# A change to a kernel

A Trainium2 kernel in Tile. Each change is traced through the code before it is run; then its result is given, and at the end why.

## The inputs

From the reference program:

~~~python
D_MODEL = 1024
BATCH = 1
SEQ = 256
DEPTH = 2
RMS_EPS = 1e-6
MIX_W = D_MODEL
A_HEADS = 4
A_HEAD_K = 128
A_HEAD_V = MIX_W // 2 // A_HEADS
A_KW = A_HEADS * A_HEAD_K
A_W = A_HEADS * A_HEAD_V
HGRN_CHUNK = 64
B_GROUPS = 4
B_W = MIX_W // 2
B_GROUP_DIM = B_W // B_GROUPS
GMLP_CHUNK = 128
EVEN_IN = 2 * A_KW + 2 * A_W + 2 * B_W
C_HEADS = 4
Q_LORA = 256
KV_LORA = 128
C_NOPE = 128
C_ROPE = 64
C_QK = C_NOPE + C_ROPE
C_V = MIX_W // 2 // C_HEADS
C_W = C_HEADS * C_V
ROPE_THETA = 10000.0
ATTN_Q_BLOCK = 128
D_HEADS = 4
D_HEAD_DIM = MIX_W // 2 // D_HEADS
D_W = D_HEADS * D_HEAD_DIM
MOBA_BLOCK = 256
MOBA_TOPK = 3
MOBA_Q_CHUNK = 64
ODD_IN = Q_LORA + KV_LORA + C_ROPE + 3 * D_W
PEER_HEADS = 8
PEER_N_KEYS = 128
PEER_N_EXPERTS = PEER_N_KEYS * PEER_N_KEYS
PEER_TOPK = 16
PEER_HALF = 128
PEER_QDIM = 2 * PEER_HALF
PEER_CHUNK = 128
GRID_W = 64
CTX_LEN = 256
N_MOD = 9
D_FF = 2816
A_HEADS_2 = 8
A_KV_HEADS = 2
A_HEAD_DIM = 64
WINDOW = 128
BLOCK = WINDOW
B_HEADS = 4
def setup_inputs(seed=0):
    out = dict(first_inputs(seed))
    for name, value in second_inputs(seed + 1).items():
        if name != "x":
            out[name + "_2"] = value
    return out
def setup_inputs(seed=0):
    import zlib
    import numpy as np
    out = dict(_drawn_inputs(seed))
    spreads = {}
    factors = {'l1_mla_cq_norm': 3.58,
     'l1_mla_q_norm': 3.876,
     'l1_mla_k_norm': 3.538,
     'l1_moba_q_norm': 4.386,
     'l1_moba_k_norm': 3.733,
     'b_mod_2': 5.022,
     'norm_g_2': 2.901,
     'w_a2_f_2': 3.355,
     'b_a_f_2': 8.0,
     'w_a2_b_2': 4.105,
     'b_a_b_2': 8.0,
     'sink_2': 64.0,
     'gla_g_2': 8.0,
     'pool_scale_2': 2.729}
    for name, (base, spread) in spreads.items():
        noise = np.random.default_rng([zlib.crc32(name.encode()), seed]).standard_normal(out[name].shape)
        drawn = base * np.exp(spread * noise) if base else spread * noise
        out[name] = jnp.asarray(drawn.astype(out[name].dtype))
    for name, factor in factors.items():
        out[name] = (out[name] * factor).astype(out[name].dtype)
    return out
~~~

## The kernel

This version passes the check below. Parts that the changes do not touch are left out, as marked.

~~~python
from contextlib import ExitStack, contextmanager
import numpy as np
import concourse.bass as bass
import concourse.tile as tile
from concourse import mybir
from concourse._compat import with_exitstack
F32 = mybir.dt.float32
F32R = mybir.dt.float32r
I32 = mybir.dt.int32
U32 = mybir.dt.uint32
AF = mybir.ActivationFunctionType
OP = mybir.AluOpType
AX = mybir.AxisListType
PSUM = bass.MemoryType.PSUM
T = 256
NDC = 8
EPS = 1e-6
NEG = -1.0e30
N_STORE = 40
N_LAG = 16
N_PARK = 3
N_MOD = 32
M_0 = 48
M_1 = 8
PAT_1 = "gggv"
PAT_0 = "gv"
M_BUFS = 3
N_ACT = 7
OH = 3
AB = 3
AHEAD = 0
LEAD_I = 6
LEAD_O = 1
LOW_R = 2000000
LOW_V = 0
N_REC = 6
PAT_F = "v"
X_DMA = 4
F_RAW = 3
F_BUFS = 3
PAT_R = "v"
PAT_G = "v"
NF = 22
CAND = [(0, 1, 16, 0), (1, 2, 8, 16), (2, 4, 5, 24), (4, 8, 3, 34), (8, 16, 1, 46)]
NCAND = 54
VEC = {}
_o = 0
for _n, _k in [
    ("l0_norm_mix", 8), ("l0_norm_ffn", 8), ("l1_norm_mix", 8), ("l1_norm_ffn", 8),
    ("lb", 12), ("hgrn_g", 4), ("gmlp_g", 4), ("cq_g", 2), ("ckv_g", 1),
    ("mla_q_g", 2), ("mla_k_g", 2), ("moba_q_g", 1), ("moba_k_g", 1),
    ("b_mod0", 72), ("b_mod1", 72), ("norm_g0", 24), ("norm_g1", 24),
    ("b_a", 4), ("gla_g", 1), ("pool_scale", 8), ("final_g", 8), ("cond", 16), ("sink", 8),
]:
    VEC[_n] = (_o, _k)
    _o += _k
NVEC = _o
class Stream:
    def __init__(self, n, ctx, name, bufs, lo_bufs):
        self.n = n
        self.raw_p = ctx.enter_context(n.tc.tile_pool(name=name + "raw", bufs=bufs))
        self.hi_p = ctx.enter_context(n.tc.tile_pool(name=name + "hi", bufs=lo_bufs))
        self.lo_p = ctx.enter_context(n.tc.tile_pool(name=name + "lo", bufs=lo_bufs))
        self.pattern = "v"
        self.count = self.lead = 0
    def raw(self, ap):
        raw = self.raw_p.tile([128, 1024], F32, tag="raw", name="raw")
        k = 1
        for s in ap.shape[1:]:
            k *= s
        dst = raw[:, 0:k]
        if len(ap.shape) == 3:
            dst = dst.rearrange("p (a b) -> p a b", a=ap.shape[1])
        self.n.nc.sync.dma_start(out=dst, in_=ap)
        return raw, k
    def unit(self, ap):
        nc = self.n.nc
        raw, k = self.raw(ap)
        hi = self.hi_p.tile([128, 1024], F32R, tag="whi", name="whi")
        low = self.lo_p.tile([128, 1024], F32R, tag="wlo", name="wlo")
        nc.scalar.copy(hi[:, 0:k], raw[:, 0:k])
        by_pool = self.count < self.lead or self.pattern[self.count % len(self.pattern)] == "g"
        eng = nc.gpsimd if by_pool else nc.vector
        self.count += 1
        eng.tensor_tensor(out=low[:, 0:k], in0=raw[:, 0:k], in1=hi.bitcast(F32)[:, 0:k], op=OP.subtract)
        return hi, low
class Net:
    def __init__(self, ctx, tc, d):
        self.ctx, self.tc, self.nc, self.d = ctx, tc, tc.nc, d
        nc = self.nc
        pool = lambda name, bufs, **k: ctx.enter_context(tc.tile_pool(name=name, bufs=bufs, **k))
        self.cp = pool("const", 1)
        self.main = Stream(self, ctx, "w", 3, 3)
        self.xn_p = None
        self.ps, self.bufs, self.rotation, self.turn = None, {}, [], 0
        self.x = self.cp.tile([128, NDC, T], F32, name="x")
        self.vec = self.cp.tile([128, NVEC], F32, name="vec")
        self.ident = self.cp.tile([128, 128], F32, name="ident")
        self.ones = self.cp.tile([128, 128], F32, name="ones")
        self.iota = self.cp.tile([128, 128], F32, name="iota")
        self.eps = self.cp.tile([128, 1], F32, name="eps")
# ... lines 102 to 107 left out
        nc.vector.memset(self.eps, EPS)
        self.stream = self.main
    def v(self, name):
        o, n = VEC[name]
        return self.vec[:, o:o + n]
    def const(self, name, pool, shape, dtype=F32):
        t = pool.tile(shape, dtype, name=name)
        self.nc.sync.dma_start(out=t, in_=self.d[name])
        return t
    @contextmanager
    def low(self, offset=1000000):
        p = self.tc.cur_priority
        self.tc.cur_priority = p + offset
        yield
        self.tc.cur_priority = p
    @contextmanager
    def using(self, **kw):
        old = {k: getattr(self, k) for k in kw}
        for k, v in kw.items():
            setattr(self, k, v)
        yield
        for k, v in old.items():
            setattr(self, k, v)
    @contextmanager
    def psum(self, **bufs):
        with self.tc.tile_pool(name="ps", bufs=1, space=PSUM, reuse_waits="tile") as ps:
            self.ps, self.bufs, self.turn = ps, bufs, 0
            self.rotation = [t for t in bufs if t not in ("ac", "fl")]
            yield
    def unit(self, ap):
        return self.stream.unit(ap)
    def split(self, y, hi, lo):
        self.nc.scalar.copy(hi, y)
        self.nc.vector.tensor_tensor(out=lo, in0=y, in1=hi.bitcast(F32), op=OP.subtract)
    def mm3(self, out, w, x, first, last):
        mm = self.nc.tensor.matmul
        mm(out, w[0], x[0], start=first, stop=False, skip_group_check=True)
        mm(out, w[0], x[1], start=False, stop=False, skip_group_check=True)
        mm(out, w[1], x[0], start=False, stop=last, skip_group_check=True)
    def proj_t(self, out, w, xn, nk=NDC, first=True, width=128, base=0):
        for k in range(nk):
            s = slice(base + k * width, base + k * width + 128)
            self.mm3(out, (w[0][:, s], w[1][:, s]), (xn[0][:, k], xn[1][:, k]), first and k == 0, k == nk - 1)
    def proj_joined(self, out, w, xn):
        mm = self.nc.tensor.matmul
        for k in range(NDC):
            s = slice(k * 128, (k + 1) * 128)
            mm(out, w[0][:, s], xn[0][:, k].rearrange("p a t -> p (a t)"), start=k == 0, stop=False,
               skip_group_check=True)
            mm(out[:, 0:T], w[1][:, s], xn[1][:, k], start=False, stop=k == NDC - 1, skip_group_check=True)
    def proj_tok(self, ap, xn, out):
        for kh in range(2):
            w = self.unit(ap[kh])
            for k in range(4):
                s = slice(k * 256, (k + 1) * 256)
                for tt in range(2):
                    ts = slice(tt * 128, (tt + 1) * 128)
                    kk = kh * 4 + k
                    self.mm3(out[:, tt], (xn[0][:, kk, ts], xn[1][:, kk, ts]), (w[0][:, s], w[1][:, s]),
                             kk == 0 and tt == 0, kk == 7)
    def bank(self, name="mm", tag=None):
        if tag is None:
            tag = self.rotation[self.turn % len(self.rotation)]
            self.turn += 1
        return self.ps.tile([128, 512], F32, tag=tag, name=name, bufs=self.bufs[tag])
    def accs(self):
        return [self.bank(f"acc{i}", "ac").rearrange("p (c t) -> p c t", c=2) for i in range(4)]
    def up(self, acc, w, h, first, last):
        for dc in range(NDC):
            s = slice(dc * 128, (dc + 1) * 128)
            self.mm3(acc[dc // 2][:, dc % 2], (w[0][:, s], w[1][:, s]), h, first and dc % 2 == 0, last)
    def residual(self, x, acc, gate=None):
        nc = self.nc
        for dc in range(NDC):
            if gate is None:
                nc.vector.tensor_tensor(out=x[:, dc], in0=acc[dc // 2][:, dc % 2], in1=x[:, dc], op=OP.add)
            else:
                nc.vector.scalar_tensor_tensor(out=x[:, dc], in0=acc[dc // 2][:, dc % 2], scalar=gate[:, dc:dc + 1],
                                               in1=x[:, dc], op0=OP.mult, op1=OP.add)
    def rstd(self, ps, out, n):
        nc = self.nc
        nc.scalar.activation(out=out, in_=ps, func=AF.Sqrt, scale=1.0 / n, bias=self.eps[0:out.shape[0]])
        nc.vector.reciprocal(out=out, in_=out)
    def norm_stat(self, x, nr):
        nc = self.nc
        ps = self.bank("nps")[:, 0:T]
        for dc in range(NDC):
            sq = nr.tile([128, T], F32, tag="sq", name="sq", bufs=2)
            nc.scalar.activation(out=sq, in_=x[:, dc], func=AF.Square)
            nc.tensor.matmul(ps, self.ones, sq, start=dc == 0, stop=dc == NDC - 1)
        r = nr.tile([128, T], F32, tag="rstd", name="rstd", bufs=1)
        self.rstd(ps, r, 1024)
        return r
    def pair(self, pool, width):
        return [(pool or self.xn_p).tile([128, NDC, width], F32R, tag="xn" + e, name="xn" + e) for e in "hl"]
# ... lines 203 to 216 left out
    def columns(self, r, pool):
        tp = self.bank("rc")
        for tt in range(2):
            self.nc.tensor.transpose(tp[:, tt * 128:(tt + 1) * 128], r[:, tt * 128:(tt + 1) * 128], self.ident)
        c = pool.tile([128, 2], F32, tag="rcol", name="rcol")
        self.nc.vector.tensor_copy(out=c, in_=tp[:, 0:T:128])
        return c
    def norm(self, x, gain, shift=None, pool=None, nr=None, r=None, joined=False):
        nc = self.nc
        with ExitStack() as st:
            nr = nr or st.enter_context(self.tc.tile_pool(name="nr", bufs=1, reuse_waits="tile"))
            r = self.norm_stat(x, nr) if r is None else r
            if joined:
                both = (pool or self.xn_p).tile([128, NDC, 2, T], F32R, tag="xnj", name="xnj")
# ... lines 231 to 233 left out
            for dc in range(NDC):
                y = nr.tile([128, T], F32, tag="sq", name="ny", bufs=2)
# ... lines 236 to 245 left out
    def head_rstd(self, pool, sel, squares, n):
        nc = self.nc
        ps = self.bank("hps")[:, 0:T]
# ... lines 249 to 252 left out
        r = pool.tile([128, T], F32, tag="hr", name="hr", bufs=2)
# ... lines 254 to 262 left out
    def scan64(self, out, mask, data):
        self.nc.vector.tensor_tensor_scan(out=out, data0=mask, data1=data, initial=0.0, op0=OP.mult, op1=OP.add)
def hgrn_gmlp(n: Net):
# ... lines 266 to 268 left out
    with ExitStack() as st:
        p = st.enter_context(n.tc.tile_pool(name="m0", bufs=1, reuse_waits="tile"))
        w2 = st.enter_context(n.tc.tile_pool(name="m0w", bufs=2, reuse_waits="tile"))
# ... lines 272 to 280 left out
        lmx = p.tile([128, 4], F32, name="lmx")
        le = p.tile([128, 3, 4], F32, name="le")
        lbv = p.tile([128, 4], F32, name="lbv")
        lbo = p.tile([128, 4], F32, name="lbo")
# ... lines 285 to 294 left out
        kk = p.tile([128, 4, T], F32, name="kk")
        qq = p.tile([128, 4, T], F32, name="qq")
        lf = p.tile([128, 4, T], F32, name="lf")
        bb = p.tile([128, 4, T], F32, name="bb")
# ... lines 299 to 315 left out
        s0 = p.tile([128, 4, T], F32, name="s0")
        s1 = p.tile([128, 4, 128], F32, name="s1")
        def tiles(kt, qt, dst):
            for tau in range(2):
                ts = slice(tau * 128, (tau + 1) * 128)
                ps = n.bank("sps").rearrange("p (h t) -> p h t", h=4)
                for h in range(4):
                    nc.tensor.matmul(ps[:, h], kt[:, h, ts], qt[:, h, ts], start=h == 0, stop=True,
                                     skip_group_check=True)
                dst(tau, ps, s0[:, :, 0:128] if tau == 0 else s1)
        tiles(kk, qq, lambda tau, ps, s: nc.vector.tensor_tensor(
            out=s, in0=ps, in1=n.ident.unsqueeze(1).to_broadcast([128, 4, 128]), op=OP.mult))
        e1 = p.tile([128, 4, T], F32, name="e1")
        e2 = p.tile([128, 4, T], F32, name="e2")
# ... lines 330 to 334 left out
        for li, m in enumerate((1, 2, 4, 8, 16, 32)):
# ... lines 336 to 338 left out
            dd = w2.tile([128, 4, T], F32, tag="dd", name="dd")
# ... lines 340 to 349 left out
        q64 = w2.tile([128, 4, T], F32, tag="dd", name="q64")
        k64 = w2.tile([128, 4, T], F32, tag="dd", name="k64")
# ... lines 352 to 358 left out
        ps = n.bank("sps").rearrange("p (h t) -> p h t", h=4)
# ... lines 360 to 363 left out
        vh = p.tile([128, 2, 512], F32, name="vh")
        vg = p.tile([128, 2, 512], F32, name="vg")
# ... lines 366 to 372 left out
        ss = p.tile([128, 8], F32, name="ss")
        sq = p.tile([128, 2, 512], F32, name="sqg")
# ... lines 375 to 383 left out
        for g in range(4):
# ... lines 385 to 387 left out
            ug = w2.tile([128, T], F32, tag="ug", name="ug")
# ... lines 389 to 394 left out
            y = w2.tile([128, T], F32, tag="y", name="y")
# ... lines 396 to 399 left out
            yh = w2.tile([128, T], F32R, tag="yh", name="yh")
            yl = w2.tile([128, T], F32R, tag="yl", name="yl")
# ... lines 402 to 404 left out
        og = p.tile([128, 4, T], F32, name="og")
# ... lines 406 to 411 left out
        oo = p.tile([128, 4, T], F32, name="oo")
        squares = []
        for h in range(4):
# ... lines 415 to 419 left out
            q = p.tile([128, T], F32, tag="osq", name="osq", bufs=4)
# ... lines 421 to 423 left out
        for h in range(4):
            y = w2.tile([128, T], F32, tag="y", name="y")
# ... lines 426 to 428 left out
            yh = w2.tile([128, T], F32R, tag="yh", name="yh")
            yl = w2.tile([128, T], F32R, tag="yl", name="yl")
# ... lines 431 to 433 left out
def peer(n: Net, layer, mod, mod_upto):
    nc, d = n.nc, n.d
    pre = f"l{layer}_"
    NS = N_STORE
    n.stream.pattern = PAT_R
    with ExitStack() as st:
        sp = st.enter_context(n.tc.tile_pool(name="pk", bufs=1, reuse_waits="tile"))
        it = sp.tile([128, 3, T], F32, name="it")
        ca = sp.tile([128, NS, T], F32, name="ca")
        xn = []
        def down_pair(i, sink):
            b = n.bank("dn", "ac").rearrange("p (u t) -> p u t", u=2)
            for u in range(2):
                w = n.unit(d[pre + "down"][i + u])
                n.proj_t(b[:, u], w, (xn[0][:, :, 0], xn[0][:, :, 1]), first=u == 0)
            sink(b)
        def down(i, sink):
            b = n.bank("dn")
            n.proj_joined(b, n.unit(d[pre + "down"][i]), xn)
            sink(b)
        with ExitStack() as sr:
            r = sr.enter_context(n.tc.tile_pool(name="rt", bufs=1, reuse_waits="tile"))
            r2 = sr.enter_context(n.tc.tile_pool(name="rt2", bufs=2, reuse_waits="tile"))
            xg, rs = n.scaled(n.x, n.v(pre + "norm_ffn"), None, r, r)
            rc = n.columns(rs, r)
            keys = r.tile([128, 16, 128], F32, name="keys")
            nc.sync.dma_start(out=keys, in_=d[pre + "keys"])
            val = r.tile([128, 2, 16, 16], F32, name="val")
            idx = r.tile([128, 2, 16, 16], U32, name="idx")
            idf = r.tile([128, 2, 16, 16], F32, name="idf")
            topv = r.tile([128, 16, 16], F32, name="topv")
            topc = r.tile([128, 16, 16], U32, name="topc")
            def top16(vals, pos, src, tmp):
                nc.vector.max(out=vals[:, 0:8], in_=src)
                nc.vector.max_index(out=pos[:, 0:8], in_max=vals[:, 0:8], in_values=src)
                nc.vector.match_replace(out=tmp, in_to_replace=vals[:, 0:8], in_values=src, imm_value=-3.0e38)
                nc.vector.max(out=vals[:, 8:16], in_=tmp)
                nc.vector.max_index(out=pos[:, 8:16], in_max=vals[:, 8:16], in_values=tmp)
            def score(j, qt):
                sc = n.bank()[:, 0:T].rearrange("p (a e) -> p a e", a=2)
                for tt in range(2):
                    nc.tensor.matmul(sc[:, tt], qt[:, tt * 128:(tt + 1) * 128], keys[:, j], start=tt == 0, stop=True,
                                     skip_group_check=True)
                for tt in range(2):
                    tmp = r2.tile([128, 128], F32, tag="tmp", name="tmp")
                    top16(val[:, tt, j], idx[:, tt, j], sc[:, tt], tmp)
            late = None
            for j in range(16):
# ... lines 482 to 484 left out
                qt = r2.tile([128, T], F32, tag="qt", name="qt")
# ... lines 486 to 493 left out
            cand = r.tile([128, 16, NCAND], F32, name="cand")
# ... lines 495 to 500 left out
            for h in range(16):
                tmp = r2.tile([128, 128], F32, tag="tmp", name="tmp")
                top16(topv[:, h], topc[:, h], cand[:, h], tmp[:, 0:NCAND])
            gt = r.tile([128, 16, 16], F32, name="gt")
            gs = r.tile([128, 16], F32, name="gs")
# ... lines 506 to 513 left out
            pos = r.tile([128, 16, 16], F32, name="pos")
            nc.vector.tensor_copy(out=pos, in_=topc)
            starts = [o + i * wb for a0, a1, wb, o in CAND for i in range(a1 - a0)]
            ra = r.tile([128, 16, 16], F32, name="ra")
            rb = r.tile([128, 16, 16], F32, name="rb")
            nc.vector.tensor_scalar(out=ra, in0=pos, scalar1=-float(starts[8]), scalar2=0.0, op0=OP.add, op1=OP.max)
            nc.vector.scalar_tensor_tensor(out=rb, in0=ra, scalar=-1.0, in1=pos, op0=OP.mult, op1=OP.add)
            for a0, a1, wb, o in CAND[:-1]:
                run = r.tile([128, 16, 16], F32, tag="run", name="run", bufs=2)
# ... lines 523 to 530 left out
            key = r.tile([128, 2, 16, 16], F32, name="key")
            oh = r.tile([128, 16, 128], F32, name="oh")
            for s, rank in ((0, ra), (1, rb)):
                for k0, k1 in ((0, 4), (4, 8), (8, 16)):
                    nk = k1 - k0
                    o = oh[:, :, 0:nk * k1].rearrange("p h (k j) -> p h k j", j=k1)
                    nc.vector.tensor_tensor(out=o, in0=rank[:, :, k0:k1].unsqueeze(3).to_broadcast([128, 16, nk, k1]),
                                            in1=n.iota[:, 0:k1].unsqueeze(1).unsqueeze(1).to_broadcast([128, 16, nk, k1]),
                                            op=OP.is_equal)
                    nc.vector.tensor_tensor(out=o, in0=o,
                                            in1=i4[:, :, s, 0:k1].unsqueeze(2).to_broadcast([128, 16, nk, k1]),
                                            op=OP.mult)
                    nc.vector.tensor_reduce(out=key[:, s, :, k0:k1], in_=o, axis=AX.X, op=OP.add)
            for tt in range(2):
                hs = slice(8 * tt, 8 * tt + 8)
                tp = n.bank("tp")
                for i, src in enumerate((key[:, 0, hs], key[:, 1, hs], gt[:, hs])):
                    nc.tensor.transpose(tp[:, i * 128:(i + 1) * 128], src.rearrange("p h k -> p (h k)"), n.ident)
                nc.vector.tensor_copy(out=it[:, :, tt * 128:(tt + 1) * 128],
                                      in_=tp[:, 0:384].rearrange("p (i t) -> p i t", i=3))
            xn.extend(n.norm(n.x, n.v(pre + "norm_ffn"), r=rs, joined=True))
            for i in range(0, NS, 2):
                down_pair(i, lambda b: nc.scalar.activation(
                    out=ca[:, i:i + 2], in_=b, func=AF.Gelu_apprx_tanh))
        with ExitStack() as sg:
            gp = sg.enter_context(n.tc.tile_pool(name="gg", bufs=1, reuse_waits="tile"))
            gg = gp.tile([128, 128 - NS, T], F32, name="gg")
            onehot = n.tc.tile_pool(name="oneh", bufs=OH, reuse_waits="tile")
            o2 = onehot.__enter__()
            for t0 in range(0, T, 4):
                a = o2.tile([128, 4, 128], F32, tag="oa", name="oa")
                b = o2.tile([128, 4, 128], F32, tag="ob", name="ob")
                g = n.bank("gps").rearrange("p (t e) -> p t e", t=4)
                by_act = t0 // 4 * N_ACT % 16 < N_ACT
                nc.vector.tensor_tensor(out=a, in0=n.iota.unsqueeze(1).to_broadcast([128, 4, 128]),
                                        in1=it[:, 0, t0:t0 + 4].unsqueeze(2).to_broadcast([128, 4, 128]),
                                        op=OP.is_equal)
                for t in range(4):
                    at = lambda s: it[:, s, t0 + t:t0 + t + 1]
                    if by_act:
                        nc.scalar.activation(out=b[:, t], in_=n.iota, func=AF.Abs, scale=-1.0, bias=at(1))
                        nc.scalar.activation(out=b[:, t], in_=b[:, t], func=AF.Relu, scale=-2.0, bias=at(2))
                    else:
                        nc.vector.tensor_scalar(out=b[:, t], in0=n.iota, scalar1=at(1), scalar2=at(2),
                                                op0=OP.is_equal, op1=OP.mult)
                for t in range(4):
                    nc.tensor.matmul(g[:, t], a[:, t], b[:, t], start=t == 0, stop=True, skip_group_check=True)
                ge = g.rearrange("p t e -> p e t")
                nc.vector.tensor_tensor(out=ca[:, :, t0:t0 + 4], in0=ca[:, :, t0:t0 + 4], in1=ge[:, 0:NS], op=OP.mult)
                nc.scalar.copy(out=gg[:, :, t0:t0 + 4], in_=ge[:, NS:128])
            n.stream.pattern = PAT_G
            onehot.__exit__(None, None, None)
            g2 = sg.enter_context(n.tc.tile_pool(name="gg2", bufs=2, reuse_waits="tile"))
            def coef(i):
                return ca[:, i] if i < NS else gg[:, i - NS]
            acc = []
            def up(i):
                if not acc:
                    acc.extend(n.accs())
                w = n.unit(d[pre + "up"][i])
                c = coef(i)
                ch = g2.tile([128, T], F32R, tag="ch", name="ch")
                cl = g2.tile([128, T], F32R, tag="cl", name="cl")
                n.split(c, ch, cl)
                n.up(acc, w, (ch, cl), i == 0, i == 127)
            done = 0
            for i in range(NS, NS + 2 * N_PARK, 2):
                def gated(b):
                    nc.scalar.activation(out=b, in_=b, func=AF.Gelu_apprx_tanh)
                    c = gg[:, i - NS:i - NS + 2]
                    nc.vector.tensor_tensor(out=c, in0=c, in1=b, op=OP.mult)
                down_pair(i, gated)
            mod.tag = "ac"
            while mod.next < mod_upto:
                mod.step(n.main.raw_p)
            mod.bank = None
            for i in range(NS + 2 * N_PARK, 128):
                def sink(b):
                    y = g2.tile([128, T], F32, tag="dy", name="dy")
                    nc.scalar.copy(out=y, in_=b[:, 0:T])
                    nc.vector.tensor_tensor(out=y, in0=b[:, T:2 * T], in1=y, op=OP.add)
                    nc.scalar.activation(out=y, in_=y, func=AF.Gelu_apprx_tanh)
                    c = gg[:, i - NS]
                    nc.vector.tensor_tensor(out=c, in0=c, in1=y, op=OP.mult)
                down(i, sink)
                while done < i + 1 - N_LAG:
                    up(done)
                    done += 1
            while done < 128:
                up(done)
                done += 1
            n.residual(n.x, acc)
def softmax_rows(n, pool, ps, blocks, scale, sink=None):
    nc = n.nc
    nb = len(blocks)
    w = blocks[-1][1]
    mx = pool.tile([128, nb], F32, tag="mx", name="mx")
    sm = pool.tile([128, nb], F32, tag="sm", name="sm")
    pr = pool.tile([128, w], F32, tag="pr", name="pr")
    for i, (a, b) in enumerate(blocks):
        nc.vector.tensor_reduce(out=mx[:, i:i + 1], in_=ps[:, a:b], axis=AX.X, op=OP.max)
    nc.vector.tensor_scalar(out=mx, in0=mx, scalar1=-scale, scalar2=None, op0=OP.mult)
    if sink is not None:
        nc.vector.tensor_scalar(out=mx, in0=mx, scalar1=sink[1], scalar2=None, op0=OP.min)
    for i, (a, b) in enumerate(blocks):
        nc.scalar.activation(out=pr[:, a:b], in_=ps[:, a:b], func=AF.Exp, scale=scale, bias=mx[:, i:i + 1],
                             accum_out=sm[:, i:i + 1])
    if sink is not None:
        es = pool.tile([128, nb], F32, tag="es", name="es")
        nc.scalar.activation(out=es, in_=mx, func=AF.Exp, bias=sink[0])
        nc.vector.tensor_tensor(out=sm, in0=sm, in1=es, op=OP.add)
    nc.vector.reciprocal(out=sm, in_=sm)
    for i, (a, b) in enumerate(blocks):
        nc.vector.tensor_scalar(out=pr[:, a:b], in0=pr[:, a:b], scalar1=sm[:, i:i + 1], scalar2=None, op0=OP.mult)
    return pr
def mla_moba(n: Net):
    nc, d = n.nc, n.d
    n.rotation = ["mm", "ac", "mm", "ac", "mm", "ac", "ac"]
    n.stream.pattern = PAT_1
    with ExitStack() as st:
        p = st.enter_context(n.tc.tile_pool(name="m1", bufs=1, reuse_waits="tile"))
        w2 = st.enter_context(n.tc.tile_pool(name="m1w", bufs=2, reuse_waits="tile"))
        xn, r = n.scaled(n.x, n.v("l1_norm_mix"), None, None, p)
        rc = n.columns(r, p)
        sel = n.const("c_sel", p, [128, 4, 128])
        causal = n.const("c_causal", p, [128, 128])
        perm = n.const("c_perm64", p, [128, 128])
        frq = n.const("c_freq", p, [128, 2])
        posi = p.tile([128, T], I32, name="posi")
        nc.sync.dma_start(out=posi, in_=d["pos"])
        ang = p.tile([128, T], F32, name="ang")
        nc.vector.tensor_copy(out=ang, in_=posi)
        nc.vector.tensor_scalar(out=ang, in0=ang, scalar1=frq[:, 0:1], scalar2=None, op0=OP.mult)
        cos = p.tile([128, T], F32, name="cos")
        sin = p.tile([128, T], F32, name="sin")
        two_pi = 2.0 * np.pi
        c1 = 6.28125
        c2 = float(np.float32(two_pi - c1))
        c2 = float(np.frombuffer(np.uint32(np.float32(c2).view(np.uint32) & 0xFFFFF000).tobytes(), np.float32)[0])
        c3 = float(np.float32(two_pi - c1 - c2))
        magic = 12582912.0
        for dst, off in ((sin, 0.0), (cos, 0.25)):
            k = w2.tile([128, T], F32, tag="kq", name="kq")
            nc.vector.tensor_scalar(out=k, in0=ang, scalar1=float(np.float32(1.0 / two_pi)), scalar2=off,
                                    op0=OP.mult, op1=OP.add)
            nc.vector.tensor_scalar(out=k, in0=k, scalar1=magic, scalar2=None, op0=OP.add)
            nc.vector.tensor_scalar(out=k, in0=k, scalar1=-magic, scalar2=None, op0=OP.add)
            nc.vector.scalar_tensor_tensor(out=dst, in0=k, scalar=-c1, in1=ang, op0=OP.mult, op1=OP.add)
            nc.vector.scalar_tensor_tensor(out=dst, in0=k, scalar=-c2, in1=dst, op0=OP.mult, op1=OP.add)
            nc.vector.scalar_tensor_tensor(out=dst, in0=k, scalar=-c3, in1=dst, op0=OP.mult, op1=OP.add)
            nc.vector.tensor_scalar(out=dst, in0=dst, scalar1=off * two_pi, scalar2=float(np.float32(np.pi)),
                                    op0=OP.add, op1=OP.min)
            nc.vector.tensor_scalar(out=dst, in0=dst, scalar1=-float(np.float32(np.pi)), scalar2=None, op0=OP.max)
            nc.scalar.activation(out=dst, in_=dst, func=AF.Sin)
        nc.vector.tensor_scalar(out=sin, in0=sin, scalar1=frq[:, 1:2], scalar2=None, op0=OP.mult)
        lat = p.tile([128, 3, T], F32, name="lat")
        lah = p.tile([128, 3, T], F32R, name="lah")
        lal = p.tile([128, 3, T], F32R, name="lal")
        pss = []
        for c in range(3):
# ... lines 691 to 693 left out
            q = w2.tile([128, T], F32, tag="lsq", name="lsq")
# ... lines 695 to 699 left out
            if c != 0:
                lr = w2.tile([128, T], F32, tag="lr", name="lr")
# ... lines 702 to 707 left out
        kpe = p.tile([128, T], F32, name="kpe")
        w = n.unit(d["w1_t"][3])
        ps = n.bank()[:, 0:T]
        n.proj_t(ps, w, xn)
        nc.vector.tensor_tensor(out=kpe, in0=ps, in1=r, op=OP.mult)
        qc = p.tile([128, 6, T], F32, name="qc")
        kc = p.tile([128, 6, T], F32, name="kc")
        vc = p.tile([128, 2, 512], F32, name="vc")
        sqp = st.enter_context(n.tc.tile_pool(name="m1s", bufs=1, reuse_waits="tile"))
        def squares(src, chunks, tag):
            out = []
            for c in range(chunks):
                q = sqp.tile([128, T], F32, tag=f"s{c}", name=f"s{c}", bufs=2)
                nc.scalar.activation(out=q, in_=src[:, c], func=AF.Square)
                out.append(q)
            return out
        qd = p.tile([128, 4, T], F32, name="qd")
        kd = p.tile([128, 4, T], F32, name="kd")
        vd = p.tile([128, 2, 512], F32, name="vd")
        def moba_project(dst, base):
            for h in range(4):
                w = n.unit(d["w1_t"][base + h])
                ps = n.bank()[:, 0:T]
                n.proj_t(ps, w, xn)
                nc.vector.tensor_tensor(out=dst[:, h], in0=ps, in1=r, op=OP.mult)
        def moba_norm(dst, g):
            sq = squares(dst, 4, "s")
            rs = n.head_rstd(p, sel, [[(q, 0, 128)] for q in sq], 128)
            for h in range(4):
                nc.vector.scalar_tensor_tensor(out=dst[:, h], in0=dst[:, h], scalar=g, in1=rs[h],
                                               op0=OP.mult, op1=OP.mult)
# ... lines 739 to 756 left out
        def mla_norm(src, gain, isq):
            sq = squares(src, 6 if isq else 4, "s")
            if not isq:
                pe = sqp.tile([128, T], F32, tag="s4", name="s4", bufs=2)
# ... lines 761 to 773 left out
        def moba_values(cg):
            b = n.bank().rearrange("p (a c) -> p a c", a=2)
            n.proj_tok(d["w1_tok"][cg], xn, b)
            for tt in range(2):
                nc.scalar.activation(out=vd[:, tt, cg * 256:(cg + 1) * 256], in_=b[:, tt], func=AF.Copy,
                                     scale=rc[:, tt:tt + 1])
# ... lines 780 to 804 left out
        ps = logits(0)
        for hh in range(8):
# ... lines 807 to 812 left out
            pt = w2.tile([128, 384], F32, tag="pt", name="pt")
# ... lines 814 to 819 left out
            yh = w2.tile([128, T], F32R, tag="yh", name="yh")
            yl = w2.tile([128, T], F32R, tag="yl", name="yl")
# ... lines 822 to 825 left out
def rotate(n, pool, y, perm, cos, sin):
    nc = n.nc
    ps = n.bank("rot")[:, 0:T]
    nc.tensor.matmul(ps, perm, y, start=True, stop=True)
    t = pool.tile([128, T], F32, tag="rt", name="rt")
    nc.vector.tensor_tensor(out=t, in0=ps, in1=sin, op=OP.mult)
    nc.vector.tensor_tensor(out=y, in0=y, in1=cos, op=OP.mult)
    nc.vector.tensor_tensor(out=y, in0=y, in1=t, op=OP.add)
class Mod:
    def __init__(self, n: Net, layer):
        self.n, self.l = n, layer
        self.m = n.cp.tile([128, 9, 2, NDC], F32, name=f"mod{layer}")
        self.next = 0
        self.bank = None
        self.tag = "ac"
    def step(self, tile_p):
        n, nc = self.n, self.n.nc
        i, k = divmod(self.next, NDC)
        self.next += 1
        raw = tile_p.tile([128, 1024], F32, tag="raw", name="mraw")
        nc.sync.dma_start(out=raw, in_=n.d["w_mod"][self.l, i, k])
        if self.bank is None:
            self.bank = n.bank("mod", self.tag)
        ps, tp = self.bank[:, 0:T], self.bank[:, T:2 * T]
        for j in range(4):
            nc.tensor.matmul(ps[32 * j:32 * j + 32], n.cond[:, k], raw[:, j * T:(j + 1) * T],
                             start=k == 0, stop=k == NDC - 1, tile_position=(0, 32 * j))
        if k == NDC - 1:
            row = tile_p.tile([128, 1024], F32, tag="raw", name="mrow")[:, 0:T]
            nc.vector.tensor_copy(out=row, in_=ps)
            for a in range(2):
                nc.tensor.transpose(tp[:, a * 128:(a + 1) * 128], row[:, a * 128:(a + 1) * 128], n.ident)
            src = tp.rearrange("p (a j r) -> p j a r", a=2, r=32)
            b = n.v(f"b_mod{self.l}")[:, i * 8:(i + 1) * 8].rearrange("p (j a) -> p j a", a=2)
            for c in range(2):
                nc.vector.tensor_tensor(out=self.m[:, i, c].rearrange("p (j a) -> p j a", a=2), in0=src[:, :, :, c],
                                        in1=b, op=OP.add)
    def gain(self, which, cond, gvec):
        m = self.m[:, which, cond]
        with self.n.low(-AHEAD):
            self.n.nc.vector.scalar_tensor_tensor(out=m, in0=m, scalar=1.0, in1=gvec, op0=OP.add, op1=OP.mult)
        return m
    def gate(self, which, cond, by):
        m = self.m[:, which, cond]
        with self.n.low(-AHEAD):
            if isinstance(by, float):
                self.n.nc.vector.tensor_scalar(out=m, in0=m, scalar1=by, scalar2=None, op0=OP.mult)
            else:
                self.n.nc.vector.tensor_tensor(out=m, in0=m, in1=by, op=OP.mult)
        return m
class Room:
    def __init__(self, n, st, tag, own=False):
        pool = lambda name, bufs: st.enter_context(n.tc.tile_pool(name=name + tag, bufs=bufs, reuse_waits="tile"))
        self.p = pool("f", 1)
        self.w2 = pool("g", 2 if own else 3)
        self.xn = pool("fx", 1) if own else None
        self.more = None if own else Stream(n, st, "f", F_RAW, F_BUFS)
        if not own:
            self.more.pattern = n.main.pattern = PAT_F
            self.more.lead, n.main.lead = LEAD_I, n.main.count + LEAD_O
def ffn(n: Net, x, mod, cond, which, wi, wo, gvec, tag, room=None):
    nc = n.nc
    with ExitStack() as st:
        room = room or Room(n, st, tag)
        p, w2 = room.p, room.w2
        gain = mod.gain(which + 1, cond, gvec)
        gate = mod.gate(which + 2, cond, 0.5)
        xn, r = n.scaled(x, gain, mod.m[:, which, cond], room.xn, p)
        acc = n.accs()
        late = None
        for f in range(NF + 1):
            if f < NF:
                t = []
                c = w2.tile([128, 2], F32, tag="c", name="c")
                for u in range(2):
# ... lines 901 to 903 left out
                    t.append(w2.tile([128, T], F32, tag=f"t{u}", name=f"t{u}"))
# ... lines 905 to 908 left out
                hh = w2.tile([128, T], F32R, tag="hh", name="hh")
                hl = w2.tile([128, T], F32R, tag="hl", name="hl")
# ... lines 911 to 913 left out
                else:
                    for o in (hh, s):
                        nc.vector.scalar_tensor_tensor(out=o, in0=t[1], scalar=c[:, 1:2], in1=s, op0=OP.add, op1=OP.mult)
                    nc.vector.tensor_tensor(out=hl, in0=s, in1=hh.bitcast(F32), op=OP.subtract)
                now = (f, n.main.unit(wo[f]), (hh, hl))
            if late is not None:
                n.up(acc, late[1], late[2], late[0] == 0, late[0] == NF - 1)
            late = now
        n.residual(x, acc, gate)
def gla_decay(n, p, w2, zg, wa2, tag, smask):
    nc = n.nc
    out = []
    for dr in range(2):
        la = w2.tile([128, 2, T], F32, tag="la", name="la")
        ab = w2.tile([128, 2, T], F32, tag="ab", name="ab")
# ... lines 929 to 938 left out
        g = p.tile([128, 2, T], F32, name=f"g{tag}{dr}")
# ... lines 940 to 948 left out
def window_gla(n: Net, mod):
    nc, d = n.nc, n.d
    sc = 1.0 / 16.0
    with ExitStack() as st:
        p = st.enter_context(n.tc.tile_pool(name="ab", bufs=1, reuse_waits="tile"))
        gx = mod.gain(4, 0, n.v("norm_g0")[:, 8:16])
        gc = mod.gain(4, 1, n.v("norm_g0")[:, 8:16])
        sel = n.const("c_sel", p, [128, 4, 128])
        causal = n.const("c_causal", p, [128, 128])
# ... lines 958 to 963 left out
        kac = p.tile([128, T], F32, name="kac")
        vac = p.tile([128, 2, 128], F32, name="vac")
        state = p.tile([128, 2, 2, 128], F32, name="state")
        kbc = p.tile([128, 2, T], F32, name="kbc")
        vbc = p.tile([128, 2, 512], F32, name="vbc")
        zgc = p.tile([128, T], F32, name="zgc")
# ... lines 970 to 972 left out
        xc = room.p.tile([128, NDC, T], F32, name="xc")
        nc.sync.dma_start(out=xc, in_=d["ctx_t"])
        first = ExitStack()
        w2 = first.enter_context(n.tc.tile_pool(name="abw", bufs=2, reuse_waits="tile"))
        def project(xn, chunks, who):
            for j, dst, fn in chunks:
                w = n.unit(d["w2_t"][j])
                ps = n.bank()[:, 0:T]
                n.proj_t(ps, w, xn)
                if fn is None:
                    nc.vector.tensor_copy(out=dst, in_=ps)
                else:
                    nc.scalar.activation(out=dst, in_=ps, func=fn)
        def values(xn, vb):
            for cg in range(2):
                b = n.bank().rearrange("p (a c) -> p a c", a=2)
                n.proj_tok(d["w2_vb"][cg], xn, b)
                nc.scalar.copy(out=vb[:, :, cg * 256:(cg + 1) * 256], in_=b)
        def window_values(xn, va):
            w = n.unit(d["w2_va"])
            b = n.bank().rearrange("p (a c) -> p a c", a=2)
            for tt in range(2):
                ts = slice(tt * 128, (tt + 1) * 128)
                for k in range(NDC):
                    s = slice(k * 128, (k + 1) * 128)
                    n.mm3(b[:, tt, 0:128], (xn[0][:, k, ts], xn[1][:, k, ts]), (w[0][:, s], w[1][:, s]),
                          k == 0 and tt == 0, k == NDC - 1)
            nc.scalar.copy(out=va, in_=b[:, :, 0:128])
        xn = n.norm(n.x, gx, mod.m[:, 3, 0], nr=w2)
        zg = p.tile([128, T], F32, name="zg")
        kb = p.tile([128, 2, T], F32, name="kb")
        qb = p.tile([128, 2, T], F32, name="qb")
        ka = p.tile([128, T], F32, name="ka")
        qa = p.tile([128, 4, T], F32, name="qa")
        va = p.tile([128, 2, 128], F32, name="va")
        vb = p.tile([128, 2, 512], F32, name="vb")
        rb = p.tile([128, 4, T], F32, name="rb")
# ... lines 1010 to 1013 left out
        sg = p.tile([128, 2, 4, T], F32, name="sg")
        qg = [p.tile([128, 2, T], F32, name=f"qg{i}") for i in range(2)]
        def scores(kt, qt, pairs, dst):
            for e in range(2):
                ro = slice(64 * e, 64 * e + 64)
                ps = n.bank("sps").rearrange("p (i c t) -> p i c t", i=2, c=2)
                for i, (si, ti) in enumerate(pairs):
                    for c in range(2):
                        nc.tensor.matmul(ps[:, i, c], kt[ro, c, si * 128:(si + 1) * 128],
                                         qt[ro, c, ti * 128:(ti + 1) * 128], start=i == 0 and c == 0, stop=True,
                                         skip_group_check=True)
                for i in range(len(pairs)):
                    dst(e, i, ps[:, i])
        def block(si, e, ti):
            return sg[:, si].rearrange("p (c e) t -> p e c t", e=2)[:, e, :, ti * 128:(ti + 1) * 128]
        for dr in range(2):
            g = gx2[dr]
            g4 = g.rearrange("p c (k j) -> p (c k) j", j=64)
            dm = w2.tile([128, 2, T], F32, tag="dm", name="dm")
# ... lines 1033 to 1036 left out
            qi = w2.tile([128, 2, T], F32, tag="qi", name="qi")
            ki = w2.tile([128, 2, T], F32, tag="ki", name="ki")
# ... lines 1039 to 1043 left out
            def put(e, i, ps):
                if dr == 0:
                    nc.vector.tensor_tensor(out=block(i, e, i), in0=ps, in1=mask, op=OP.mult)
                else:
                    t = w2.tile([128, 2, 128], F32, tag="sb", name="sb")
                    nc.vector.tensor_tensor(out=t, in0=ps, in1=mask, op=OP.mult)
                    nc.gpsimd.tensor_tensor(out=block(i, e, i), in0=block(i, e, i), in1=t, op=OP.add)
            scores(ki, qi, [(0, 0), (1, 1)], put)
        for dr in range(2):
# ... lines 1053 to 1055 left out
            el = w2.tile([128, 2, 4], F32, tag="el", name="el")
            nc.scalar.activation(out=el.rearrange("p c k -> p (c k)").unsqueeze(2), in_=g4[:, :, last:last + 1],
                                 func=AF.Exp, scale=sc)
            q6 = w2.tile([128, 2, T], F32, tag="qi", name="q6")
            k6 = w2.tile([128, 2, T], F32, tag="ki", name="k6")
# ... lines 1061 to 1071 left out
            run = w2.tile([128, 2, 4], F32, tag="run", name="run")
# ... lines 1073 to 1094 left out
        nsink = p.tile([128, 8], F32, name="nsink")
# ... lines 1096 to 1099 left out
        with n.low(), n.using(stream=stream, rotation=["fl"]):
            ffn(n, xc, mod, 1, 0, d["f1i0"], d["f1o0"], n.v("norm_g0")[:, 0:8], "c", room)
        xcn = n.norm(xc, gc, mod.m[:, 3, 1], pool=room.xn, nr=room.p)
        n.rotation = ["mm", "fl"]
        with n.low(LOW_R):
# ... lines 1105 to 1109 left out
        w2 = decays.enter_context(n.tc.tile_pool(name="acw", bufs=2, reuse_waits="tile"))
# ... lines 1111 to 1113 left out
        for dr in range(2):
# ... lines 1115 to 1117 left out
            ke = w2.tile([128, 2, T], F32, tag="ke", name="ke")
            k4 = ke.rearrange("p c (k j) -> p (c k) j", j=64)
            k5 = ke.rearrange("p c (k j) -> p c k j", j=64)
            el = w2.tile([128, 2, 4], F32, tag="el", name="el")
# ... lines 1122 to 1128 left out
            run = w2.tile([128, 2, 4], F32, tag="run", name="run")
# ... lines 1130 to 1143 left out
            kt = w2.tile([128, 2, 2, 128], F32, tag="kt", name="kt")
# ... lines 1145 to 1156 left out
        p = st.enter_context(n.tc.tile_pool(name="ao", bufs=1, reuse_waits="tile"))
        w3 = st.enter_context(n.tc.tile_pool(name="aw", bufs=AB, reuse_waits="tile"))
        acc = n.accs()
        row = [slice(0, 64), slice(64, 128)]
        def logits(c, qt):
            lg = [n.bank("sc") for e in range(2)]
            qs = slice(qt * 128, (qt + 1) * 128)
            o = 128 if qt == 0 else 0
            for k, cols in ((ka, slice(0, T)), (kac, slice(T, 2 * T))):
                for e in range(2):
                    nc.tensor.matmul(lg[e][:, cols], qa[row[e], c, qs], k[row[e]], start=k is ka, stop=False,
                                     skip_group_check=True)
            for e in range(2):
                nc.tensor.matmul(lg[e][:, o:o + 128], n.ident, causal if qt == 0 else upper, start=False, stop=True,
                                 skip_group_check=True)
            return lg
        def attend(c, qt, lg, pt):
            for e in range(2):
                h = c + 4 * e
                pr = softmax_rows(n, w3, lg[e], [(0, 512)], 0.125, sink=(n.v("sink")[:, h:h + 1], nsink[:, h:h + 1]))
                tp = n.bank("tp")
                for i in range(4):
                    nc.tensor.transpose(tp[:, i * 128:(i + 1) * 128], pr[:, i * 128:(i + 1) * 128], n.ident)
                cp = nc.vector.tensor_copy if qt else nc.scalar.copy
                cp(out=pt[e][:, :, qt * 128:(qt + 1) * 128], in_=tp.rearrange("p (k t) -> p k t", k=4))
        def mixed(c, pt):
            po = n.bank("po")
            for kt in range(4):
                vv = va if kt < 2 else vac
                for e in range(2):
                    nc.tensor.matmul(po[row[e], 0:T], vv[:, kt % 2, row[e]], pt[e][:, kt], start=kt == 0, stop=kt == 3,
                                     tile_position=(0, 64 * e), skip_group_check=True)
            yh = w3.tile([128, T], F32R, tag="yh", name="yh")
            yl = w3.tile([128, T], F32R, tag="yl", name="yl")
            n.split(po[:, 0:T], yh, yl)
            n.up(acc, n.unit(d["w2_out"][c]), (yh, yl), c == 0, c == 3)
        def recurrence():
            oo = p.tile([128, 4, T], F32, name="oo")
            squares = []
            for h in range(4):
# ... lines 1197 to 1204 left out
                q = p.tile([128, T], F32, tag="osq", name="osq", bufs=4)
# ... lines 1206 to 1208 left out
            for h in range(4):
                y = w3.tile([128, T], F32, tag="y", name="y")
# ... lines 1211 to 1213 left out
                yh = w3.tile([128, T], F32R, tag="yh", name="yh")
                yl = w3.tile([128, T], F32R, tag="yl", name="yl")
# ... lines 1216 to 1220 left out
        for i, (c, qt) in enumerate(steps):
            ahead = logits(*steps[i + 1]) if i + 1 < len(steps) else None
            if qt == 0:
                pts[c] = [w3.tile([128, 4, T], F32, tag=f"pt{e}", name=f"pt{e}") for e in range(2)]
# ... lines 1225 to 1230 left out
        mixed(3, pts[3])
        n.residual(n.x, acc, mod.m[:, 5, 0])
def pool_mix(n: Net, mod):
    nc, d = n.nc, n.d
    with ExitStack() as st:
        p = st.enter_context(n.tc.tile_pool(name="pm", bufs=1, reuse_waits="tile"))
        gain = mod.gain(4, 0, n.v("norm_g1")[:, 8:16])
        gate = mod.gate(5, 0, n.v("pool_scale"))
        z = p.tile([128, 4, 2, T], F32, name="z")
        band = p.tile([128, 4, 2, T], F32, name="band")
        raw = p.tile([128, 4, 2 * T], F32, name="praw")
        wh = p.tile([128, 4, 2 * T], F32R, name="pwh")
        wl = p.tile([128, 4, 2 * T], F32R, name="pwl")
        sh = p.tile([128, NDC, 128], F32R, name="psh")
        sl = p.tile([128, NDC, 128], F32R, name="psl")
        sw = p.tile([128, 4, T], F32, name="psw")
        for g in range(4):
            nc.sync.dma_start(out=raw[:, g], in_=d["w_pool"][g])
        nc.sync.dma_start(out=band, in_=d["c_band"])
        shift = mod.m[:, 3, 0].unsqueeze(2).to_broadcast([128, NDC, 128])
        nc.scalar.copy(sh, shift)
        nc.vector.tensor_tensor(out=sl, in0=shift, in1=sh.bitcast(F32), op=OP.subtract)
        for g in range(4):
            n.split(raw[:, g], wh[:, g], wl[:, g])
        def part(g, c):
            return wh[:, g, c * T:(c + 1) * T], wl[:, g, c * T:(c + 1) * T]
# ... lines 1257 to 1277 left out
        rc = p.tile([128, 2], F32, name="rcol")
# ... lines 1279 to 1289 left out
def condition(n: Net):
    nc = n.nc
    n.cond = n.cp.tile([128, NDC, 32], F32, name="cond")
    nc.vector.memset(n.cond, 0.0)
    nc.scalar.activation(out=n.cond[:, :, 0:2], in_=n.v("cond").rearrange("p (c k) -> p k c", c=2), func=AF.Silu)
def final_norm(n: Net, out):
    nc = n.nc
    with n.tc.tile_pool(name="fin", bufs=1, reuse_waits="tile") as p:
        r = n.norm_stat(n.x, p)
        y = p.tile([128, NDC, T], F32, name="y")
        g = n.v("final_g")
        for dc in range(NDC):
            nc.vector.scalar_tensor_tensor(out=y[:, dc], in0=n.x[:, dc], scalar=g[:, dc:dc + 1], in1=r,
                                           op0=OP.mult, op1=OP.mult)
            if dc % 2 == 1:
                nc.sync.dma_start(out=out[:, dc - 1:dc + 1], in_=y[:, dc - 1:dc + 1])
STAGES = ["mix0", "peer0", "mix1", "peer1", "mod0", "mod1", "ffn1_0", "mixb0", "ffn2_0", "ffn1_1", "mixb1",
          "ffn2_1", "final"]
@with_exitstack
def two_blocks_kernel(ctx: ExitStack, tc: tile.TileContext, d, out, stages=None):
# ... lines 1310 to 1314 left out
    def aside(m, p, upto):
        m.tag = "fl"
        while m.next < upto:
            m.step(p)
        m.bank = None
    for s in stages:
        with tc.tile_pool(name="xn", bufs=1, reuse_waits="tile") as n.xn_p:
            if s in ("mix0", "mix1"):
                with n.psum(ac=4, mm=3, fl=1), tc.tile_pool(name="mod", bufs=M_BUFS, reuse_waits="tile") as p:
                    with n.low():
                        aside(mods[0], p, M_0 if s == "mix0" else 72)
                        if s == "mix1":
                            aside(mods[1], p, mods[1].next + M_1)
                    (hgrn_gmlp if s == "mix0" else mla_moba)(n)
            elif s.startswith("peer"):
                with n.psum(ac=4, mm=2, m2=2):
                    peer(n, int(s[4]), mods[1], N_MOD if s[4] == "0" else 72)
            elif s.startswith("mod"):
                with n.psum(ac=4, mm=2, fl=2), tc.tile_pool(name="mod", bufs=3, reuse_waits="tile") as p:
# ... lines 1334 to 1350 left out
def _chunks(v):
    v = np.asarray(v)
    return v.reshape(-1, 128).T
def _units_t(w, cols=None):
    w = np.asarray(w)
    if cols is not None:
        w = w[:, cols]
    k, m = w.shape
    return w.reshape(k // 128, 128, m // 128, 128).transpose(2, 1, 0, 3).reshape(m // 128, 128, k)
def _units_tok(w):
    w = np.asarray(w)
    m = w.shape[1]
    return w.reshape(2, 4, 128, m // 256, 256).transpose(3, 0, 2, 1, 4).reshape(m // 256, 2, 128, 1024)
# ... lines 1364 to 1380 left out
    same = s // 64 == t // 64
    c["c_gla"] = np.stack([(same & (s <= t)).astype(f), (same & (s >= t)).astype(f)], 1)
    def swap(half):
        blk = 2 * half
        return (s // blk * blk + (s % blk + half) % blk == t).astype(f)
# ... lines 1386 to 1404 left out
    def tr(x):
        return np.asarray(x).reshape(T, NDC, 128).transpose(2, 1, 0)
# ... lines 1407 to 1469 left out
def kernel(**inputs):
# ... lines 1471 to 1474 left out
    d = {k: nc.dram_tensor(k, a.shape, mybir.dt.from_np(a.dtype), kind="ExternalInput").ap()
         for k, a in arrays.items()}
    out = nc.dram_tensor("out_0_dram", (128, NDC, T), F32, kind="ExternalOutput").ap()
# ... lines 1478 to 1483 left out
~~~

## The check

Each version is built for the chip and then run in the instruction-level simulator with its race detector on. The run must end, and the outputs must be finite and agree with the reference within bounds. A version can fail by a data race, a semaphore race, a deadlock, NaN or inf, wrong values, a read of memory that it has not written, or a refusal by the build. The simulator fills memory that was never written with NaN and refuses most reads of bytes that still belong to an earlier tile. Tile gives a tile its slot at its first write; tiles of one tag take their slots in the order in which the code first writes them, while other ready work may be reordered; a deadlock over slots is found when the kernel is built.

## Change 1, to the kernel above

~~~diff
--- before.py
+++ after.py
@@ -601,7 +601,7 @@
                     nc.vector.tensor_tensor(out=c, in0=c, in1=b, op=OP.mult)
                 down_pair(i, gated)
             mod.tag = "ac"
-            while mod.next < mod_upto:
+            while mod.next < mod_upto - 8:
                 mod.step(n.main.raw_p)
             mod.bank = None
             for i in range(NS + 2 * N_PARK, 128):
@@ -613,6 +613,10 @@
                     c = gg[:, i - NS]
                     nc.vector.tensor_tensor(out=c, in0=c, in1=y, op=OP.mult)
                 down(i, sink)
+                if mod.next < mod_upto:
+                    mod.step(n.main.raw_p)
+                    if mod.next == mod_upto:
+                        mod.bank = None
                 while done < i + 1 - N_LAG:
                     up(done)
                     done += 1
~~~

### Trace

1. Hunk one: the `while` before the long down loop now stops at `mod_upto - 8`, so eight fewer `mod.step` calls run there. `mod.bank = None` still follows. Hunk two: after each `down(i, sink)`, while `mod.next < mod_upto`, one `mod.step(n.main.raw_p)` runs, and the bank is dropped once `mod_upto` is reached. Touched: PSUM tag "ac" (`mod.tag = "ac"`), SBUF tag "raw" of `n.main.raw_p`, the slice `self.m[:, i, c]`, and the DMA from `w_mod`.

2. Indices. For peer0, `N_MOD` is 32. The printed mix0 stage advances only `mods[0]`, so `mods[1].next` starts at 0. The early loop runs steps 0 to 23, three whole groups of `NDC` = 8. The late steps are 24 to 31: `divmod(24, 8)` is (3, 0) and `divmod(31, 8)` is (3, 7). For peer1 the late steps are 64 to 71, i = 8. Both begin at k = 0 and finish at k = 7, so the `start=k == 0` and `stop` flags fall on whole groups. The loop has 128 − 46 = 82 trips, so all eight steps fit. Indexing is sound.

3. Operands. The matmuls, the transposes and the copy into `row` are the same instructions on the same kinds of tile; only their place moves. `n.cond` and `w_mod` do not depend on that place. Nothing here is illegal for an engine.

4. Is the mod bank ever shared with an accumulator? `self.bank = n.bank("mod", self.tag)` makes its own tile of tag "ac", and two live tiles do not share a slot. The Trainium skill's PSUM page says a `first_mm` matmul clears bits over the whole 2 KiB bank in the quadrants it writes, so sharing would be harmful, but separate slots rule that out. The cost is that the tile occupies one of the slots instead.

5. Count those slots. `n.psum(ac=4, mm=2, m2=2)` gives "ac" four banks. Trip i = 46 (`NS + 2 * N_PARK` = 40 + 6): `down(46)` uses `n.bank("dn")` from the rotation mm, m2. Then step 24 sees `mod.bank` None, takes one "ac" tile and writes it with four matmuls at k = 0. The earlier `down_pair` tiles and the early mod bank have finished accessors and release their slots.

6. Same trip, next lines: `while done < i + 1 - N_LAG` has limit 31, so `up(0)` to `up(30)` are all emitted now. `up(0)` runs `acc.extend(n.accs())`, which asks for four more "ac" tiles. First writes on that tag go in code order: mod bank, acc0, acc1, acc2, acc3. The first four fill the slots. acc3, first written at dc = 6 of `up(0)`, needs the mod bank released, because the other three accumulators live until `n.residual(n.x, acc)`.

7. When is the mod bank released? Its accessors run to step 31: the k = 7 matmul, the copy of `ps`, the transposes into `tp`, and the reads of `src`. Step 31 is emitted at trip i = 53; step 25 at i = 47.

8. Can the scheduler pull steps 25 to 31 ahead of the blocked `up(0)`? Each needs a tile by `tile_p.tile([128, 1024], F32, tag="raw", name="mraw")` from `n.main.raw_p`, the pool of `Stream(self, ctx, "w", 3, 3)`: three raw slots, three "whi", three "wlo". `n.unit` draws from the same stream, as `self.stream = self.main` and `peer` sets no other; a change in the unseen part of `two_blocks_kernel` is not assumed. First writes of "raw" go in code order, so step 25's raw comes after the raws of `up(0)` to `up(30)` and of `down(47)`.

9. Follow those units. `up(0)` holds its hi and lo until its dc = 6 and 7 matmuls run, and those wait for acc3. `up(1)` and `up(2)` also write acc3 and stay unfinished, so at most three hi/lo pairs are held. `up(3)` has no hi slot, hence its raw cannot be drained; the raws of `up(3)`, `up(4)` and `up(5)` fill the raw pool. `up(6)` gets none, and step 25 stands far behind it. The tags "ch" and "cl", with two buffers, pin the ups even sooner.

10. The ring therefore closes: acc3 waits for the mod bank, the mod bank waits for step 31, step 31 waits for raw slots, and those wait for ups that wait for acc3. Before the change, `mod.bank = None` and the last mod access stood ahead of every `up`, so no later access held the slot.

11. Weighing: indices, operands and zero regions hold. The slot cycle depends on no timing, arises in the first peer stage, and would be met when the kernel is built. The forecast is a deadlock over the "ac" and "raw" slots.

Verdict before the run: it deadlocks (chance of passing: 3 in 100).

### Result

The version deadlocked.

~~~text
DeadlockException: Deadlock detected!
Tile ch_5602 (needed by I-5604, InstTensorCopy from kernel.py::140) is waiting for a slot of tag 'ch' (without tag= or offset=, a tile's tag is its name) of pool 'gg2' (bufs=2); all of that tag's slots are held by ch_5534, ch_5568.
Tile acc3_5527 (needed by I-5556, InstMatmult from kernel.py::144) is waiting for a slot of tag 'ac' of pool 'ps' (bufs=4); all of that tag's slots are held by acc0_5524, acc1_5525, acc2_5526, mod_5519.
Tile whi_5632 (needed by I-5634, InstTensorCopy from kernel.py::81) is waiting for a slot of tag 'whi' (without tag= or offset=, a tile's tag is its name) of pool 'whi' (bufs=3); all of that tag's slots are held by whi_5530, whi_5564, whi_5598.
Tile raw_5732 (needed by I-5733, InstDMACopy from kernel.py::74) is waiting for a slot of tag 'raw' (without tag= or offset=, a tile's tag is its name) of pool 'wraw' (bufs=3); all of that tag's slots are held by raw_5630, raw_5664, raw_5698.
If the tiles on a line above must be live at the same time, raise bufs= for their tag or give some of them another tag.
  line 1482, in kernel: with tile.TileContext(nc, schedule_with_timeline_sim=True) as tc:
~~~

## Trying a fix

Steps 6 to 10 found it: acc3_5527 waits because mod_5519 holds a slot of "ac"; raw_5732, whi_5632 and ch_5602 queue behind. The eight late steps need a bank outside "ac", which the accumulators fill; "mm" has turnover, and changing only the tag keeps the interleaving.

~~~diff
--- before.py
+++ after.py
@@ -605,4 +605,5 @@
                 mod.step(n.main.raw_p)
             mod.bank = None
+            mod.tag = "mm"
             for i in range(NS + 2 * N_PARK, 128):
                 def sink(b):
~~~

The late mod bank takes one of two "mm" slots, so four "ac" slots stay free for the accumulators and the ups drain the raw ring. Down banks keep one "mm" and two "m2" slots; each is released by its sink, which needs no mod result. No PSUM is added. The remaining risk is the new mixing of mod and weight loads in the three raw slots, where another slot order or semaphore race could show; a pass looks likely. Chance of passing: 88 in 100.

The patched version passed the check.

The pass confirms that the late bank can live in "mm" while all eight late steps stay in the loop; the patched version was not run on a chip. The patch cures the fault, adds no order beyond slot waits, and gives up one of two "mm" slots for down banks during those trips. "The eight late steps need a bank outside "ac"" is too strong: ending them before `up(0)` would also do.

## Why change 1 failed

The check's rule decides it: a tile waits for a slot of its tag, and tiles of one tag are first written in code order. Before the change, `while mod.next < mod_upto` finished every mod group ahead of the first `n.accs()`, so `ac=4` had no fifth claimant.

On a chip. The build stops while the instructions are being ordered, so no program exists and nothing reaches a chip.

The trace in hindsight. The forecast was right. Steps 5 and 6 decided it, with acc3 as the fifth claimant on four banks; steps 8 and 9 closed the ring through "raw". The recount agrees: 40 + 6 = 46, 128 − 46 = 82 trips, limit 47 − 16 = 31, late steps 24 to 31 at trips 46 to 53. The message bears out the remark in step 9 that "ch" pins the ups sooner. The pass of the patched version, which moves only the late bank's tag, shows that the shared raw pool closes no ring once the accumulators have their four slots. The start of `mods[1].next` at 0 in step 2, and the first peer stage in step 11, rest partly on left-out lines; the message names no stage.

To carry over. When work holding a multi-step PSUM accumulator moves into a loop that also allocates the other tiles of that tag, count the live tiles against `bufs` and check whether the step that ends the accumulator needs slots queued behind the tile that would wait for it.
